# Encoder layer: attention and pooling mix, projection, gated feed-forward, Strassen-style products

A Trainium2 kernel in Tile, and a series of changes to it. Each change is traced through the code, then its result is given.

The fp32 operands of each product are split into a rounded high part and a remainder (`split`), and TensorE, scheduled by hand in program order, multiplies the parts into PSUM banks of one tag `ps` with eight slots. The feed-forward block runs seven-product block multiplication: `Factors` loads the weight blocks, builds all but one of their sums by accumulating DMAs on the gpsimd queue, and rounds each into a pair of `w4` tiles ahead of use. `h_sums` builds the matching activation sums in the `h` tiles of `sums_pool`, one slot per tag. Sums of the down-projection weights are built in DRAM mostly by paced DMAs (`more_sums`) and read later by `first_right`. All semaphores come from tracked tile accesses; `issue_after` only adds queue order.

## The inputs

The reference program's inputs, by name, type and shape:

~~~text
x: float32 [1, 512, 2048]
pre_mix_g: float32 [1, 2048]
w_in: float32 [1, 2048, 4096]
rel_bias: float32 [1, 8, 257]
pool_w: float32 [1, 4, 256, 256]
pool_scale: float32 [1, 1024]
w_o: float32 [1, 2048, 2048]
post_mix_g: float32 [1, 2048]
pre_ffn_g: float32 [1, 2048]
w_up: float32 [1, 2048, 11264]
conv_w: float32 [1, 3, 11264]
conv_b: float32 [1, 11264]
w_down: float32 [1, 5632, 2048]
post_ffn_g: float32 [1, 2048]
~~~

## The kernel

This version passes the check below. Parts that the changes do not touch are left out, as marked.

~~~python
import math
from contextlib import ExitStack, nullcontext
import concourse.bass as bass
import concourse.tile as tile
from concourse import mybir
from concourse._compat import with_exitstack
from concourse.masks import make_identity
F32 = mybir.dt.float32
F32R = mybir.dt.float32r
AF = mybir.ActivationFunctionType
ALU = mybir.AluOpType
AX = mybir.AxisListType
P = 128
S = 512
D = 2048
NT = S // P
KD = D // P
CHUNK = 64
HEADS = 8
DH = 128
ATTN = HEADS * DH
WINDOWS = (2, 4, 8, 16)
F = 5632
KF = F // P
EPS = 1e-6
WARM = 9
NU = KF // 2
PLAIN = 1
CU = 4
AHEAD = 3
SCALE = 1.0 / math.sqrt(DH)
PAD = 16
WIDE = S + 64
V_PREMIX = 0
V_PREFFN = V_PREMIX + KD
V_PSCALE = V_PREFFN + KD
V_CONV = V_PSCALE + 8
V_ALL = V_CONV + 4 * 2 * KF
def f32(ap):
    return ap.bitcast(F32)
def rows(w, r0, c0, a, b):
    return w[r0:r0 + a * P, c0:c0 + b].rearrange("(a p) c -> p a c", p=P)
class Weights:
    def __init__(self, specs, load, made, ahead, raws):
        self.specs, self.load, self.made, self.ahead, self.tiles, self.used = specs, load, made, ahead, [], 0
        self.limit, self.raws, self.loaded = len(specs), raws, []
    def prefetch(self, n=None):
        self.prefetch_to(self.used + (self.ahead if n is None else n))
    def prefetch_to(self, upto):
        upto = min(self.limit, upto)
        while len(self.tiles) < upto:
            while len(self.loaded) < min(self.limit, len(self.tiles) + 1 + self.raws):
                self.loaded.append(self.load(*self.specs[len(self.loaded)]))
            self.tiles.append(self.made(*self.loaded[len(self.tiles)]))
    def get(self, name, ahead=None):
        assert self.specs[self.used][0] == name, (self.specs[self.used][0], name)
        self.used += 1
        self.prefetch(0)
        self.prefetch(ahead)
        tile_, self.tiles[self.used - 1] = self.tiles[self.used - 1], None
        return tile_
@with_exitstack
def encoder_layer(ctx: ExitStack, tc: tile.TileContext, x, xT, vecs, rel, post_mix, post_ffn,
                  w_qk, w_v, w_u, pool_w, w_o, w_up, w_down, out):
    nc = tc.nc
    ctx.enter_context(tc.manual_schedule(engines={mybir.EngineType.PE}))
    const = ctx.enter_context(tc.tile_pool(name="const", bufs=1))
    phase = ctx.enter_context(ExitStack())
    big = phase.enter_context(tc.tile_pool(name="big", bufs=1))
    mixing = ctx.enter_context(ExitStack())
    psum = ctx.enter_context(tc.tile_pool(name="psum", bufs=8, space=bass.MemoryType.PSUM))
    dram = ctx.enter_context(tc.tile_pool(name="dram", bufs=1, space=bass.MemoryType.DRAM))
    def place(pool, n):
        pool.tile([P, n // 4], F32, tag="place", bufs=1, name="place")
    place(const, 96)
    def bank(name):
        return psum.tile([P, 512], F32, tag="ps", name=name)
    def acc8(name, which, dt=F32):
        return acc.tile([P, 2048], dt, tag="acc" + which, bufs=2, name=name)
    def raw4(name):
        return big.tile([P, 1024], F32, tag="raw", bufs=5, name=name)
    def w4(name):
        return big.tile([P, 1024], F32R, tag="w4", bufs=8, name=name)
    vec = const.tile([P, V_ALL], F32, name="vec")
    nc.sync.dma_start(vec[:, :V_CONV], vecs[:, :V_CONV])
    ident = const.tile([P, P], F32, name="ident")
    make_identity(nc, ident)
    ones = const.tile([P, 1], F32, name="ones")
    nc.vector.memset(ones, 1.0)
    early = const.tile([P, P], F32, name="early")
    nc.vector.memset(early, 0.0)
    table = const.tile([P, 1], F32, name="table")
    nc.scalar.activation(table, ones, AF.Copy)
    mhalf = const.tile([P, NT], F32, name="mhalf")
    nc.vector.memset(mhalf, -0.5)
# ... lines 96 to 98 left out
    def col(v, i):
        return vec[:, v + i:v + i + 1]
    def split(hi, lo, src, scale=None):
        if scale is None:
            rounded = nc.scalar.activation(hi, src, AF.Copy)
            rest = nc.vector.tensor_sub(lo, src, f32(hi))
        else:
            rounded = nc.scalar.activation(hi, src, AF.Copy, scale=scale)
            rest = nc.vector.scalar_tensor_tensor(lo, src, scale, f32(hi), op0=ALU.mult, op1=ALU.subtract)
        split.last, split.rest = rounded.ins, rest.ins
        return rounded.ins
    def load_w(name, src, a, b):
# ... lines 111 to 115 left out
        return name, raw, n, a
    def round_w(name, raw, n, a):
        hi, lo = w4(name + "h"), w4(name + "l")
        split(hi[:, :n], lo[:, :n], raw[:, :n])
        return tuple(v[:, :n].rearrange("p (a b) -> p a b", a=a) for v in (hi, lo))
    def mm3(ps, l, r, first, last, onto=False):
        nc.tensor.matmul(ps, l[0], r[0], start=first, stop=False, skip_group_check=onto)
        low = ps if len(r[1].shape) == 2 else ps.rearrange("p (a b) -> p a b", a=2)
        nc.tensor.matmul(low, l[0], r[1], start=False, stop=False, skip_group_check=onto)
        nc.tensor.matmul(ps, l[1], r[0], start=False, stop=last, skip_group_check=onto)
    def mm2(ps, w, pairs, fresh, turned):
        def wide(kb, last):
            nc.tensor.matmul(ps, w[0][:, kb], pairs[kb][0], start=fresh and not kb, stop=last,
                             skip_group_check=not fresh)
        def narrow(kb, last):
            pair, hi = pairs[kb]
            sl = slice(hi * pair.shape[-1] // 2, (hi + 1) * pair.shape[-1] // 2)
# ... lines 133 to 138 left out
    def new_pair(name, a, b):
        return big.tile([P, 2, a, b], F32R, tag="hT", bufs=4, name=name)
    AT = (1, 0), (2, 3)
    def new_gT():
        return [big.tile([P, 4, 4, S // 2], F32R, tag="hT", bufs=4, name=f"gT{i}") for i in range(4)]
    def g_half(gT, kb, t):
        return tuple(gT[kb // 4][:, kb % 4, at, :] for at in AT[t])
# ... lines 146 to 151 left out
    def g_tokens(gT, kb, t):
        return tuple(v[:, t % 2 * P:(t % 2 + 1) * P] for v in g_half(gT, kb, t // 2))
# ... lines 154 to 156 left out
    def two(v):
        return v.rearrange("p (a b) -> p a b", a=2)
    def part(w, *idx):
        return tuple(v[(slice(None),) + idx] for v in w)
# ... lines 161 to 169 left out
    def qk_specs(h):
        return [[(f"{what}{h}_{i}", w_qk[h, n, i], 8, P) for i in range(2)] for n, what in enumerate("qk")]
    VORDER = tuple(range(8)), (4, 5, 6, 7, 0, 1, 2, 3)
    def v_specs(i):
        return [(f"v{i}_{c}", w_v[i, c], 2, 512) for c in VORDER[i]]
    def u_specs(j):
        return [(f"u{j}_{i}", w_u[j, i], 8, P) for i in range(2)]
    def pm_spec(g):
        return [(f"pm{g}", pool_w[g].rearrange("(a p) c -> p a c", p=P), 2, 256)]
    WO = 1, 2, 5, 3, 6, 7, 4
    wo_sum = {i: [dram.tile([P, 8, 512], F32, name=f"wt{i}{cc}") for cc in range(2)] for i in (5, 6, 7, 4)}
# ... lines 181 to 183 left out
    def wo_specs(i, cc):
        whole = wo_sum[i][cc] if i in wo_sum else wo_block(cc, *{1: (0, 0), 2: (1, 0), 3: (1, 1)}[i])
        parts = [slice(2 * k, 2 * k + 2) for k in range(4)]
        return [(f"wo{i}_{cc}_{k}", whole[:, sl, :], 2, 512)
                for k, sl in enumerate(parts)]
    def first_block(cc, j, l):
        cs = slice(l * D // 2 + cc * S, l * D // 2 + (cc + 1) * S)
        return w_down[:2 * P * CU, cs].rearrange("(u j p) n -> p u j n", j=2, p=P)[:, :, j, :]
    READY = (0, 1), (1, 1), (0, 2)
    ready_w = {at: [dram.tile([P, CU, S], F32, name=f"rw{at[0]}{at[1]}{p}") for p in "hl"] for at in READY}
    ready_parts = [(at, j) for at in READY for j in range(2)]
    specs = v_specs(0)
    FIRST_PART = len(specs)
# ... lines 197 to 213 left out
    first_sum = {i: [dram.tile([P, CU, S], F32, name=f"t{i}{cc}") for cc in range(2)] for i in (5, 7, 6, 4)}
    def sums_in_dram():
        def pace():
            v = const.tile([P, 1], F32, tag="pace", bufs=4, name="pace")
            with tc.issue_after(split.rest):
                nc.vector.memset(v, 0.0)
            return nc.gpsimd.memset(v, 1.0).ins
        def copy(dest, source):
            if more_sums.paced:
                with tc.issue_after(pace()):
                    nc.gpsimd.dma_start(dest, source)
                return
            with tc.issue_after(load_w.last):
                nc.sync.dma_start(dest, source)
        def add(dest, source):
            with tc.issue_after(pace()) if more_sums.paced else nullcontext():
                nc.gpsimd.dma_start(dest, source, accum_op=ALU.add)
# ... lines 231 to 245 left out
    sums_step = sums_in_dram()
    def more_sums(n):
        for _ in range(n):
            next(sums_step, None)
    more_sums.paced = True
    RR = const.tile([P, 2, S], F32, name="RR")
    R, ssum = RR[:, 0, :], RR[:, 1, :]
    rt = const.tile([P, NT], F32, name="rt")
    T = S // 2
    hsum, early_x, mixing_w = (ctx.enter_context(ExitStack()) for _ in range(3))
    place(hsum.enter_context(tc.tile_pool(name="place_ph", bufs=1, side="right")), 224)
    ph = hsum.enter_context(tc.tile_pool(name="ph", bufs=1, side="right", reuse_waits="tile"))
    px = early_x.enter_context(tc.tile_pool(name="px", bufs=1, reuse_waits="tile"))
    ms = {i: ph.tile([P, 8, 2, T], F32R, tag=f"s{i}", name=f"s{i}") for i in (5, 3, 6)}
    xt = {q: px.tile([P, 4, S], F32, tag=f"x{q}", name=f"xT{q}") for q in (2, 3, 0, 1)}
# ... lines 261 to 283 left out
    zqk = [dram.tile([P, 2, S], F32, name=f"zqk{h}") for h in range(HEADS)]
    vd = [dram.tile([P, NT, 512], F32, name=f"vd{i}") for i in range(2)]
    pooled = dram.tile([P, 6, S], F32, name="pooled")
# ... lines 287 to 308 left out
    def scaled(q):
        for kb in range(4 * q, 4 * q + 4):
            v = xt[q][:, kb % 4, :]
            with tc.issue_after(last_split):
                if kb == 8:
                    nc.scalar.activation(ssum, v, AF.Square)
                else:
                    sq = px.tile([P, S], F32, tag="sq", bufs=2, name="sq")
# ... lines 317 to 321 left out
    def x_sums():
        for i in range(2):
            yield from scaled(2 + i)
            yield from scaled(i)
            a11, a21, a12, a22 = (xt[2 * k + i][:, :, t * T:(t + 1) * T] for k in range(2) for t in range(2))
            def keep(n, v):
                split(*(ms[n][:, 4 * i:4 * i + 4, p, :] for p in range(2)), v)
            nc.vector.tensor_sub(a22, a22, a21)
# ... lines 330 to 337 left out
    class Pairs:
        RAW, AHEAD = 8, 4
# ... lines 340 to 347 left out
        def load(self, k, i):
            def raw(what, tile_, m, kh):
                load_w.last = nc.sync.dma_start(tile_, w_qk[k + 1, m, kh]).ins
                self.raw[k, what] = tile_
            if i == 1:
                raw("x", raw4("wx") if not k else p0.tile([P, 1024], F32, tag="wx", bufs=3, name="wx"), 0, 0)
                raw("w", raw4("ww"), 1, 0)
            elif i == 2:
                raw("z", raw4("wz"), 0, 1)
            elif i == 5:
                raw("y", raw4("wy") if k else p0.tile([P, 1024], F32, tag="wx", bufs=3, name="wy"), 1, 1)
        def make(self, k, i):
# ... lines 360 to 374 left out
            self.made.append(tuple(v.rearrange("p (a b) -> p a b", a=8) for v in (hi, lo)))
        def prefetch(self, n):
            if n <= 0:
                return
            while self.loaded < min(len(self.order), self.used + n + self.RAW - self.AHEAD):
                self.load(*self.order[self.loaded])
                self.loaded += 1
            while len(self.made) < min(len(self.order), self.used + n):
                self.make(*self.order[len(self.made)])
            over = self.used + n - len(self.order)
            if over > 0:
                weights.prefetch_to(FIRST_PART + 1 + over)
        def get(self):
            while self.order[self.used][0] is None:
                self.used += 1
            self.used += 1
            self.prefetch(self.AHEAD)
            v, self.made[self.used - 1] = self.made[self.used - 1], None
            return v
# ... lines 394 to 396 left out
    for n, _ in enumerate(v_steps(0, psv)):
# ... lines 398 to 401 left out
        if n == 9:
# ... lines 403 to 405 left out
            p0 = mixing_w.enter_context(tc.tile_pool(name="p0", bufs=1, reuse_waits="tile"))
# ... lines 407 to 409 left out
    def z_tile():
        return p0.tile([P, 2, S], F32, tag="z", bufs=2, name="z")
# ... lines 412 to 417 left out
    BANK = {1: "a", 6: "a", 7: "a", 4: "a", 5: "g", 3: "g", 2: "d"}
    FIRST = 1, 5, 2
    TURNED = 6, 7, 4
# ... lines 421 to 426 left out
    def qk_tile(tag, n, bufs=1):
        return p0.tile([P, n, 2, T], F32, tag=tag, bufs=bufs, name=tag)
    def whole_of(v):
        return v.rearrange("p a b c -> p (a b c)")
# ... lines 431 to 462 left out
    def restore():
        for i in range(2):
            v = p0.tile([P, 1024], F32, tag="wx", bufs=3, name=f"xr{i}").rearrange("p (a b) -> p a b", a=4)
# ... lines 466 to 489 left out
    acc = mixing.enter_context(tc.tile_pool(name="acc", bufs=1, reuse_waits="tile"))
    mixT = [acc8(f"mixT{i}", "A").rearrange("p (a b) -> p a b", a=4) for i in range(2)]
    def mix(kb):
        return mixT[kb // 4][:, kb % 4, :]
    with tc.tile_pool(name="p1", bufs=2, reuse_waits="tile") as p1:
        def t512(tag, dt=F32, bufs=2):
            return p1.tile([P, S], dt, tag=tag, bufs=bufs, name=tag)
        recip = p1.tile([P, len(WINDOWS), PAD], F32, name="recip", bufs=1)
# ... lines 498 to 501 left out
        for tag, bufs in (("u", 1), ("us", 2)):
            p1.tile([P, WIDE], F32, tag=tag, bufs=bufs, name="place")
        t512("bias", bufs=2)
        for tag, dt in (("zq", F32), ("qkh", F32R), ("qkl", F32R)):
            p1.tile([P, 2, S], dt, tag=tag, bufs=1, name="place")
        pth = p1.tile([P, 1408], F32R, tag="pth", bufs=1, name="pth")
        ptl = p1.tile([P, 1408], F32R, tag="ptl", bufs=1, name="ptl")
        PT_AT, PT_Q = (0, 512, 896, 1152), (0, P, 2 * P, 2 * P)
# ... lines 510 to 513 left out
        def project(name, between=None):
            ps = bank(name)
            for i in range(2):
                if i and between:
                    between()
                w = weights.get(f"{name}_{i}")
                for j in range(8):
                    kb = 8 * i + j
                    mm3(ps, part(w, j), g_both(hT, kb), kb == 0, kb == KD - 1)
            return ps
# ... lines 524 to 527 left out
        def load_z(h):
            state["z", h] = p1.tile([P, 2, S], F32, tag="zq", bufs=1, name="zq")
            with tc.issue_after(load_w.last if h == 1 else restore.last):
                nc.sync.dma_start(state["z", h], zqk[h])
        def ready_head(h):
            v = state.pop(("z", h))
            with tc.issue_after(split.rest):
                nc.vector.tensor_mul(v, v, RR)
            pair = [p1.tile([P, 2, S], F32R, tag="qk" + p, bufs=1, name="qk" + p) for p in "hl"]
            split(*pair, v)
            state["qk", h] = [tuple(p[:, n, :] for p in pair) for n in range(2)]
            if h + 1 < HEADS:
                load_z(h + 1)
        def v_load(i):
            vh, vl = (acc8(f"v{p}{i}", "B", F32R).rearrange("p (a b) -> p a b", a=NT) for p in "hl")
            nc.sync.dma_start(f32(vl), vd[i])
            state["v"] = vh, vl
# ... lines 545 to 549 left out
        def scores(h):
            (q, k), bias = state.pop(("qk", h)), state.pop(("bias", h))
            with tc.issue_after(split.rest):
                nc.vector.memset(bias[:CHUNK, S - CHUNK:], -1e30)
            products = [bank(f"s{h}_{t}") for t in range(1, NT)]
            products = [products[0][:, 256:], *products]
            for t in range(NT):
                m = max(2, t + 1) * P
                sl = slice(t * P, (t + 1) * P)
                mm3(products[t][:, :m], (q[0][:, sl], q[1][:, sl]), (k[0][:, :m], k[1][:, :m]), True, True)
            for t in range(NT):
                n, ps = (t + 1) * P, products[t]
                s = t512("s", bufs=4)
                nc.vector.scalar_tensor_tensor(s[:, :n], ps[:, :n], SCALE, bias[:, S - n:],
                                               op0=ALU.mult, op1=ALU.add)
                nm = p1.tile([P, 1], F32, tag="st", bufs=16, name="nm")
                nc.vector.tensor_reduce(nm, s[:, :n], axis=AX.X, op=ALU.max, negate=True)
                sm = p1.tile([P, 1], F32, tag="st", bufs=16, name="sm")
                nc.scalar.activation(s[:, :n], s[:, :n], AF.Exp, bias=nm, accum_out=sm)
                rs = p1.tile([P, 1], F32, tag="st", bufs=16, name="rs")
                nc.vector.reciprocal(rs, sm)
                nc.vector.tensor_scalar_mul(s[:, :n], s[:, :n], rs)
                state["p", h, t] = s
            if h + 1 < HEADS:
                load_bias(h + 1)
        def turn(h):
            probs = [state.pop(("p", h, t)) for t in range(NT)]
            pts = [bank(f"pt{h}_{k}") for k in range(3)]
            pts = [pts[0], pts[1][:, P:], pts[2][:, 2 * P:], pts[1][:, :P]]
            for k in (0, 1, 3, 2):
                for t in range(k, NT):
                    nc.tensor.transpose(pts[k][:, (t - k) * P:(t - k + 1) * P],
                                        probs[t][:, k * P:(k + 1) * P], ident)
            for k in range(NT):
                n, at = S - k * P, PT_AT[k] + k * P - PT_Q[k]
                split(pth[:, at:at + n], ptl[:, at:at + n], pts[k])
        def values(h):
            ps = bank(f"a{h}")
            d = slice((h % 4) * DH, (h % 4 + 1) * DH)
            for k in range(NT):
                sl = slice(PT_AT[k], PT_AT[k] + S - PT_Q[k])
                mm3(ps[:, PT_Q[k]:], part(state["v"], k, d), (pth[:, sl], ptl[:, sl]), k == 0, k == NT - 1)
            nc.scalar.activation(mix(h), ps, AF.Copy)
        def pool_keep(g, j, ps):
            w = WINDOWS[g]
            u = p1.tile([P, WIDE], F32, tag="u", bufs=1, name="u")[:, :PAD + S]
# ... lines 596 to 598 left out
            while step < w:
                nxt = p1.tile([P, WIDE], F32, tag="us", bufs=2, name="us")[:, :PAD + S]
# ... lines 601 to 604 left out
            edge = p1.tile([P, PAD], F32, tag="uf", bufs=4, name="uf")
# ... lines 606 to 613 left out
        def pool_mix(g, keep_):
            w = weights.get(f"pm{g}")
            d = [state.pop(("pool", g, a)) for a in range(2)]
            for j in range(2):
# ... lines 618 to 620 left out
                keep_(HEADS + 2 * g + j, ps, col(V_PSCALE, 2 * g + j))
        def keep_mix(kb, ps, scale):
            nc.scalar.activation(mix(kb), ps, AF.Copy, scale=scale)
        def spill_mix(kb, ps, scale):
            if kb % 2 == 0:
                state["mx"] = raw4("mx").rearrange("p (a b) -> p a b", a=2)
# ... lines 627 to 633 left out
        for h in range(3):
# ... lines 635 to 642 left out
            if h:
                values(h - 1)
                more_sums(1)
            run(1)
            ready_head(h + 1)
            run(1)
            turn(h)
            if not h:
                v_ready()
        run(1)
        v_spill(1, psv)
        def mid(h):
            def step():
                values(h)
                if h == 2:
                    scores(3)
                elif h + 2 < HEADS:
                    ready_head(h + 2)
                if h == 3:
                    v_load(1)
                more_sums(2 if h in (3, 4) else 1)
            return step
        for j in range(8):
            ps = project(f"u{j}", mid(2 if j == 0 else j + 1) if j not in (1, 7) else None)
            if j == 0:
                ready_head(4)
            if j == 2:
# ... lines 670 to 712 left out
        ONTO = 6, 3, 7, 4
# ... lines 714 to 733 left out
    x2d = [dram.tile([P, D], F32, name=f"x2d{t}") for t in range(2, NT)]
    place(ctx.enter_context(tc.tile_pool(name="place", bufs=1, side="right")), 224)
    summed = ctx.enter_context(ExitStack())
    sums_pool = summed.enter_context(tc.tile_pool(name="ps", bufs=1, side="right", reuse_waits="tile"))
    p3 = mixing.enter_context(tc.tile_pool(name="p3", bufs=1, reuse_waits="tile"))
    def h8(n, name, dt=F32):
        return sums_pool.tile([P, 2048], dt, tag=f"h{n}", name=name)
    if True:
# ... lines 742 to 745 left out
        small = p3.tile([P, 64], F32, name="small")
# ... lines 747 to 760 left out
        def square(v, total):
            junk = p3.tile([P, D // 2], F32, tag="junk", name="junk")
            nc.scalar.activation(junk[:, :v.shape[-1]], v, AF.Square, accum_out=total)
        def scaled(y, l, cs=slice(0, D // 2)):
            g = gain[:, l * D // 2 + cs.start:l * D // 2 + cs.stop]
            nc.vector.tensor_mul(y[:, :, cs], y[:, :, cs], g[:, None, :].to_broadcast([P, 2, cs.stop - cs.start]))
# ... lines 767 to 789 left out
        a22 = wo_left("a22", 1, 1, [acc8(f"a22{p}", "A", F32R).rearrange("p (a b) -> p a b", a=8) for p in "hl"])
        def finish(y, cc, ps, t0, l, at):
            add_out(y, cc, ps)
            for t in range(2):
                square(y[:, t, columns(cc)], ssq[:, t0 + t, at:at + 1])
            scaled(y, l, columns(cc))
        def norm(t0):
            r = rm[:, t0:t0 + 2, :]
            nc.vector.reduce_sum(r[:, :, 0], ssq[:, t0:t0 + 2, :], axis=AX.X)
# ... lines 799 to 802 left out
        def load_x(t, tile_):
            xn[t] = tile_
            nc.sync.dma_start(xn[t], x[t * P:(t + 1) * P, :])
        def x2(t0, y, l, cs):
            for t in range(2):
                v = xn[t0 + t][:, l * D // 2 + cs.start:l * D // 2 + cs.stop]
                nc.vector.scalar_tensor_tensor(v, y[:, t, cs], rm[:, t0 + t, l:l + 1], v, op0=ALU.mult, op1=ALU.add)
        def keep_x(t0, behind=None):
            for t in range(t0, t0 + 2):
                for l in range(2):
                    with tc.issue_after(behind) if behind else nullcontext():
                        square(xn[t][:, l * D // 2:(l + 1) * D // 2], ssq2[:, t, l:l + 1])
                nc.sync.dma_start(x2d[t - 2] if t >= 2 else out[t * P:(t + 1) * P, :], xn[t])
        def norm_x(t0):
            r = rn[:, t0:t0 + 2]
            nc.vector.reduce_sum(r, ssq2[:, t0:t0 + 2, :], axis=AX.X)
            nc.vector.tensor_scalar(r, r, 1.0 / D, EPS, op0=ALU.mult, op1=ALU.add)
            nc.gpsimd.tensor_tensor(r, r, mhalf[:, :2], op=ALU.pow)
        hn, wholes = {}, {}
        def quarter(k, t, i):
            return tuple(hT[2 * k + i][:, :, at, :] for at in AT[t])
        def turn_back(t0, pair, ps):
            for k in range(2):
                kb = 2 * pair + k
                for t in range(2):
                    nc.tensor.matmul(ps[:, k * T + t * P:k * T + (t + 1) * P], hn[t0 + t][:, kb * P:(kb + 1) * P],
                                     ident, start=not k and not t, stop=True, is_transpose=True,
                                     skip_group_check=True)
            v = wholes[pair // 4, t0 // 2]
            for k in range(2):
                kb = 2 * pair + k
                nc.scalar.activation(v[:, kb % 8, :], ps[:, k * T:(k + 1) * T], AF.Copy, scale=col(V_PREFFN, kb))
            if pair % 2:
                i = pair // 2 % 2
                split(*quarter(pair // 4, t0 // 2, i), v[:, 4 * i:4 * i + 4, :])
        def whole_tile(v):
            return v.rearrange("p (a b) -> p a b", a=8)
# ... lines 840 to 868 left out
        def first_half(q):
            for i in range(2):
                turn_back(0, (0, 1, 4, 5, 2, 3, 6, 7)[2 * q + i], wo_banks[4 + (2 * q + i) % 4])
        finish_last(0, wo_product(4, 0, a22, first_half))
        load_x(3, h8(0, "x3"))
        class Factors:
            RAW, AHEAD = 10, 4
            def __init__(self):
                n = 2 * NU - PLAIN
                self.alone, self.open = (1, 2, 3, n - 1), False
                place_of = {1: 0, 6: 8, 2: 2, 7: 10, 5: 4, 4: 12, 3: 6}
                begin = [(0, 1), (1, 1), (0, 2), (2, 1), (1, 2), (3, 1), (2, 2), (3, 2)]
                lone = {5: 0, 3: 2, 6: 4, 7: 6, 4: 8}
                end = [(n - 1, 5), (n - 2, 6), (n - 1, 3), (n - 1, 1), (n - 2, 7), (n - 1, 6), (n - 2, 4),
                       (n - 1, 7), (n - 1, 2), (n - 1, 4)]
                place = {(1, 5): 1, (1, 3): 5, (2, 5): 7, (2, 3): 10, (3, 3): 12, (4, 1): 17}
                order = sorted([(place.get((k, i), 5 * k + at), k, i) for k in range(4) for i, at in lone.items()] +
                               [(place.get((k, i), 18.5 + 7 * (k - 4) + at), k, i) for k in range(4, n) for i, at in place_of.items()])
                self.order = begin + [(k, i) for _, k, i in order if (k, i) not in begin + end] + end
                self.order[8:8] = [("w", q) for q in range(4 * PLAIN)]
                self.raw, self.made, self.loaded, self.used = {}, [], 0, 0
                self.early, self.behind, self.ahead = {}, {}, self.AHEAD - 1
            def block(self, k, m, kh):
                return w_up[(PLAIN + k) // 2, (PLAIN + k) % 2, m, kh]
            def load(self, k, i):
                def raw(what, tile_, m, kh):
                    nc.sync.dma_start(tile_, self.block(k, m, kh))
                    self.raw[k, what] = tile_
                if k == "w":
                    weights.loaded.append(weights.load(*specs[len(weights.loaded)]))
                    return
                if i == 1 and (k, "w") not in self.raw:
                    raw("w" if k in self.alone else "x", raw4("wx") if k < 4 else raw_x("wx"), 0, 0)
                elif i == 5 and k in self.alone[:3]:
                    raw("x", raw_x("wx"), 0, 0)
                    self.add(k, "x", 1, 0)
                elif i == 5 and k == self.alone[-1]:
                    raw("w", raw_x("wx"), 0, 0)
                    raw("x", raw_x("wx"), 1, 0)
                elif i == 3:
                    raw("y", raw4("wy"), 1, 1)
                elif i == 2:
                    raw("z", raw4("wz"), 0, 1)
            def add(self, k, what, m, kh):
                nc.gpsimd.dma_start(self.raw[k, what], self.block(k, m, kh), accum_op=ALU.add)
            def make(self, k, i):
                if k == "w":
                    weights.tiles.append(weights.made(*weights.loaded[len(weights.tiles)]))
                    self.made.append(None)
                elif (k, i) in self.early:
                    self.made.append(self.early.pop((k, i)))
                else:
                    with tc.issue_after(self.behind[k, i]) if (k, i) in self.behind else nullcontext():
                        self.made.append(self.parts(k, i))
            def make_early(self, k, i):
                if (k, i) not in self.order[:len(self.made)]:
                    self.early[k, i] = self.parts(k, i)
            def parts(self, k, i):
                what = {1: "w" if k in self.alone else "x", 3: "y", 7: "y", 2: "z"}.get(i, "x")
                v = self.raw[k, what]
                if (k, i) == (self.alone[-1], 5):
                    nc.vector.tensor_add(v, v, self.raw[k, "w"])
                hi, lo = w4("wfh"), w4("wfl")
                split(hi, lo, v)
                if i == 1 and k not in self.alone:
                    self.add(k, "x", 1, 0)
                elif i == 5:
                    self.add(k, "x", 1, 1)
                elif i == 6:
                    self.add(k, "x", 0, 1)
                elif i == 3:
                    self.add(k, "y", 1, 0)
                return tuple(v.rearrange("p (a b) -> p a b", a=8) for v in (hi, lo))
            def prefetch(self, n):
                ahead = self.used + n + self.RAW - self.AHEAD
                ahead = ahead if self.open else min(ahead, 12)
                while self.loaded < min(len(self.order), ahead) and n > 0:
                    self.load(*self.order[self.loaded])
                    self.loaded += 1
                while len(self.made) < min(len(self.order), self.used + n):
                    self.make(*self.order[len(self.made)])
            def get(self):
                self.used += 1
                self.prefetch(0)
                self.prefetch(self.ahead if self.open else min(self.AHEAD - 1, 9 - self.used))
                v, self.made[self.used - 1] = self.made[self.used - 1], None
                return v
        factors = Factors()
        ps4 = wo_product(4, 1, a22, lambda q: factors.prefetch(q + 1))
        finish_last(1, ps4)
        norm(2)
        x2(2, y21, 0, whole)
        x2(2, y22, 1, whole)
        keep_x(2)
        norm_x(2)
        for t in range(2, 4):
            hn[t] = acc8(f"hn{t}", "A")
        for l in range(2):
            cs = slice(l * D // 2, (l + 1) * D // 2)
            nc.scalar.activation(hn[2][:, cs], xn[2][:, cs], AF.Copy, scale=rn[:, 2:3])
            nc.vector.tensor_scalar_mul(hn[3][:, cs], xn[3][:, cs], rn[:, 3:4])
        for k in range(2):
            wholes[k, 1] = whole_tile(h8(2 + k, f"a2{k + 1}"))
    NC = (NU - 2) // CU
    H, C = S // 2, D // 2
    gd = [[dram.tile([P, CU, 2, H], F32, name=f"gd{c}_{i}") for i in range(2)] for c in range(NC)]
    gd_last = [dram.tile([P, 2, S], F32, name=f"gd{u}") for u in (NU - 2, NU - 1)]
    sums = {n: dram.tile([2 * P, C], F32, name=f"sum{n}") for n in ("11", "12", "21", "22")}
    pr = None
    later, turns = {}, {}
    def right_tile(tag, name, dt=F32R):
        n = turns[tag] = turns.get(tag, -1) + 1
        if later and n % (2 + LATER[tag]) >= 2:
            return later[tag](name, dt)
        return pr.tile([P, CU, S], dt, tag=tag, bufs=2, name=name)
    LATER = {"raw1": 1, "wh": 2, "wl": 1}
    def raw1(name, dt=F32):
        return right_tile("raw1", name, dt)
    def right(c, cc):
        def load(j, l):
            b = later["raw2"](f"b{j}{l}") if j else raw1(f"b{j}{l}")
            r, cs = 256 * CU * c, slice(l * C + cc * S, l * C + (cc + 1) * S)
            nc.sync.dma_start(b, w_down[r:r + 256 * CU, cs].rearrange(
                "(u j p) n -> p u j n", j=2, p=P)[:, :, j, :])
            return b
        b = {}
        order = yield
        while True:
            i = order
            if (c, (cc, i)) in ready_first:
                hi, lo = right_tile("wh", "bh"), right_tile("wl", "bl")
                for v, source in zip((hi, lo), ready_w[cc, i]):
                    with tc.issue_after(first_right.part) if first_right.part else nullcontext():
                        first_right.part = nc.gpsimd.dma_start(v, source.bitcast(F32R)).ins
                order = yield hi, lo
                continue
            if c == 0:
                v = first_right(cc, i, raw1 if (ORDER0.index((cc, i)) - len(ready_first)) % 5 < 3 else later["raw2"])
            else:
                for jl in {1: (11, 12), 6: (22,), 2: (21,)}.get(i, ()):
                    b[jl] = load(jl // 10 - 1, jl % 10 - 1)
                if i == 5:
                    nc.vector.tensor_add(b[11], b[11], b[12])
                if i == 7:
                    nc.vector.tensor_add(b[12], b[22], b[12])
                if i == 6:
                    nc.vector.tensor_add(b[11], b[11], b[22])
                if i == 4:
                    nc.vector.tensor_add(b[21], b[21], b[11])
                v = b[{1: 11, 5: 11, 7: 12, 6: 11, 2: 21, 3: 22, 4: 21}[i]]
            hi, lo = right_tile("wh", "bh"), right_tile("wl", "bl")
            split(hi, lo, v)
            order = yield hi, lo
    def first_right(cc, i, ring):
        v = ring(f"t{i}")
        source = first_sum[i][cc] if i in first_sum else first_block(cc, *{2: (1, 0), 3: (1, 1)}[i])
        with tc.issue_after(first_right.last) if first_right.last else nullcontext():
            first_right.last = nc.sync.dma_start(v, source).ins
        return v
    first_right.last = first_right.part = None
    ready_first = [(0, at) for at in READY]
    ORDER = 1, 5, 6, 3, 7, 2, 4
    ORDER0 = tuple((cc, i) for i in (1, 2, 5, 6, 3, 7, 4) for cc in range(2))
    CHAIN = {1: "a", 6: "a", 7: "a", 4: "a", 5: "g", 3: "g", 2: "d"}
    ENDS = {2: "11", 3: "12", 7: "22", 4: "21"}
# ... lines 1034 to 1043 left out
    def keep_product(c, cc, i):
        ps = chains[cc, CHAIN[i]]
        def copied():
            v = later["part"]("part")
            for t in range(2):
# ... lines 1049 to 1078 left out
    def flat(v):
        return v.rearrange("p a b -> p (a b)")
    if True:
# ... lines 1082 to 1094 left out
        def gate(u, z):
            if u == NU - 1:
                a = raw1("ca")[:, :2, :]
            else:
                a = two(holder("zc")[1])
            for j in range(2):
                taps(z[:, j, :], 2 * u + j, a[:, j, :])
            nc.scalar.activation(flat(a), flat(a), AF.Gelu_apprx_tanh)
            return a
# ... lines 1104 to 1118 left out
        def plain_z(ps):
            z = new_z()
            for j, sign in enumerate((1.0, -1.0)):
                nc.scalar.activation(z[:, j, :], ps[j], AF.Copy, scale=sign)
            return z
        T = S // 2
# ... lines 1125 to 1134 left out
        def h_sums():
            def keep(n, i, at, v):
                hs.setdefault(n, {})[i] = h8(at, f"h{n}{i}", F32R).rearrange("p (a b c) -> p a b c", a=4, b=2)
                split(*(hs[n][i][:, :, p, :] for p in range(2)), v)
            halves = [[wholes[k, t][:, 4 * i:4 * i + 4, :] for k in range(2) for t in range(2)] for i in range(2)]
            for i, (a11, a21, a12, a22) in enumerate(halves):
                nc.vector.tensor_sub(a22, a22, a21)
                keep(5, i, (1, 0)[i], a22)
                nc.vector.tensor_sub(a21, a11, a21)
                nc.vector.scalar_tensor_tensor(a22, a22, -1.0, a11, op0=ALU.mult, op1=ALU.subtract)
                keep(6, i, (4, 5)[i], a22)
            factors.make_early(1, 5)
            for i, (a11, a21, a12, a22) in enumerate(halves):
                nc.vector.scalar_tensor_tensor(a12, a22, -1.0, a12, op0=ALU.mult, op1=ALU.subtract)
            for i in range(2):
                split(*quarter(0, 1, i), halves[i][1])
            for i in range(2):
                keep(3, i, (3, 2)[i], halves[i][2])
                if not i:
                    factors.make_early(0, 6)
        banks, gates = {}, {}
        zs = {}
        def pair_tile(tag, n, bufs=1):
            return p3.tile([P, n, 2, T], F32, tag=tag, bufs=bufs, name=tag)
        def wide(v):
            return v.rearrange("p a b c -> p (a b c)")
        def keep(k, i):
            if i == 1:
                banks[k, "d"] = bank(f"qd_{k}")
                keep.copied = nc.scalar.activation(banks[k, "d"], banks[k, "a"], AF.Copy).ins
            elif i == 2:
                v, d = first_parts[:, k % 4, :], banks.pop((k, "d"))
                zs[k, "1"] = v
                nc.scalar.activation(v, d[:, :T], AF.Copy)
                nc.vector.tensor_add(v, d[:, T:], v)
            elif i in (5, 3) and k < 4:
                return
            elif i == 5:
                zs[k, "5"] = raw_x("zb")[:, :S] if k == end else holder("m8")[1]
                nc.scalar.activation(zs[k, "5"], banks[k, "g"], AF.Copy)
            elif i == 6:
                m = raw_x("zm") if k == end else holder("m8")[2]
                zs[k, "m"] = m.rearrange("p (a b c) -> p a b c", a=2, b=2)
                v = wide(zs[k, "m"][:, :1])
                keep.copied = nc.scalar.activation(v, banks[k, "a"], AF.Copy).ins
                nc.vector.tensor_add(v, banks[k, "g"] if k < 4 else banks.pop((k, "g")), v)
                if k < 4:
                    nc.vector.tensor_add(v, banks.pop((k, "e")), v)
            elif i == 7:
                v = wide(zs[k, "m"][:, 1:])
                keep.copied = nc.scalar.activation(v, banks[k, "a"], AF.Copy).ins
                nc.vector.tensor_add(v, banks.pop((k, "g")) if k < 4 else zs.pop((k, "5")), v)
            elif i == 4:
                keep_all(k)
# ... lines 1189 to 1202 left out
        def seven(k, i):
            w = factors.get()
            at = "e" if i == 3 and k < 4 else BANK[i]
            fresh = i in (1, 5) or at == "e"
            if fresh:
                banks[k, at] = bank(f"q{at}_{k}")
            mm2(banks[k, at], w, [h_factor(i, kb) for kb in range(8)], fresh, i in TURNED)
# ... lines 1210 to 1215 left out
        first_parts = p3.tile([P, 4, T], F32, tag="junk", name="first_parts")
# ... lines 1217 to 1220 left out
        def turn(*which):
            for pair in which:
                turn_back(2, pair, bank(f"xt{pair}"))
        for k, i in factors.order[:7]:
            start(k, i)
        turn(0, 1)
        behind_h = [(split.last, split.rest)]
        start(3, 2)
        turn(2, 3)
        behind_h.append((split.last, split.rest))
        factors.open = True
        turn(4, 5)
        ups = [bank(f"up0_{j}") for j in range(2)]
        for q in range(4):
            factors.used += 1
            factors.prefetch(0)
            with ExitStack() as behind_split:
                for ins in behind_h[q] if q < 2 else ():
                    behind_split.enter_context(tc.issue_after(ins))
                factors.prefetch((1, 2, 3, factors.AHEAD)[q])
            w = weights.get(f"w00_{q}", 0)
            for kb in range(4 * q, 4 * q + 4):
                for j in range(2):
                    mm3(ups[j], part(w, j, slice(kb % 4 * P, (kb % 4 + 1) * P)), g_both(hT, kb),
                        kb == 0, kb == KD - 1)
            more_sums(1)
            if not q:
                turn(6, 7)
            if q == 1:
                factors.make_early(0, 5)
                factors.make_early(0, 3)
                h_sums()
        first_z = plain_z(ups)
        rights, firsts = [right(0, cc) for cc in range(2)], []
        for r in rights:
            next(r)
        def next_first():
            cc, i = ORDER0[len(firsts)]
            r = rights[cc].send(i)
            firsts.append((firsts[0][0] if firsts else first_left(), r))
        for k, i in factors.order[8 + 4 * PLAIN:]:
            seven(k, i)
            keep(k, i)
            if (k, i) == (0, 6):
                factors.behind[0, 4], factors.ahead = keep.copied, factors.AHEAD
                with tc.issue_after(keep.copied):
                    gates[0] = gate(0, first_z)
            if (k, i) in ((2, 7), (5, 1)):
                u, z = zs.pop("late")
                with tc.issue_after(keep.copied):
                    gates[u] = gate(u, z)
            if (k, i) == (end, 6):
                summed.close()
                pr = ctx.enter_context(tc.tile_pool(name="pr", bufs=2, side="right", reuse_waits="tile"))
# ... lines 1275 to 1282 left out
    with tc.tile_pool(name="p4", bufs=2, reuse_waits="tile") as p4:
        def ring(tag, shape, n):
            return lambda name, dt=F32: p4.tile([P, *shape], dt, tag=tag, bufs=n, name=name)
# ... lines 1286 to 1297 left out
        def left(c):
            def load(i):
                g = half_g(f"gc{i}")
                nc.sync.dma_start(g, gd[c][i])
                return [g[:, :, j, :] for j in range(2)]
# ... lines 1303 to 1305 left out
            while True:
# ... lines 1307 to 1320 left out
                i = yield hi, lo
        def factors():
            for c in range(NC):
                ls, made = left(c), {}
# ... lines 1325 to 1397 left out
        def piece(tag, bufs, n=S):
            return p4.tile([P, n], F32, tag=tag, bufs=bufs, name=tag)
        parts, scaled, ssqs, befores = [[] for _ in range(NT)], [[] for _ in range(NT)], {}, {}
        def last(t, cols):
            ps = bank(f"yl{t}")[:, :cols.stop - cols.start]
            for i in range(2):
# ... lines 1404 to 1460 left out
def kernel(x, pre_mix_g, w_in, rel_bias, pool_w, pool_scale, w_o, post_mix_g,
# ... lines 1462 to 1469 left out
    def cols(v):
        return v.reshape(-1, P).T
# ... lines 1472 to 1489 left out
    for name, a in ins.items():
        a = np.ascontiguousarray(a)
        arrays[f"in_{name}"] = a
        aps.append(nc.dram_tensor(f"in_{name}", a.shape, mybir.dt.from_np(a.dtype), kind="ExternalInput").ap())
    out = nc.dram_tensor("out_0", (S, D), F32, kind="ExternalOutput").ap()
# ... lines 1495 to 1499 left out
~~~

## The check

Each version is built for the chip and then run in the instruction-level simulator with its race detector on. The run must end, and the outputs must be finite and agree with the reference within bounds. A version can fail by a data race (a PSUM bank conflict among them), a semaphore race, a deadlock, NaN or inf, wrong values, a read of memory that it has not written, or a refusal by the build. The simulator fills memory that was never written with NaN and refuses most reads of bytes that still belong to an earlier tile. Tile gives a tile its slot at its first write; tiles of one tag take their slots in the order in which the code first writes them, while other ready work may be reordered; a deadlock over slots is found when the kernel is built.

## Change 1, to the kernel above

~~~diff
--- before.py
+++ after.py
@@ -881,13 +881,12 @@
                 lone = {5: 0, 3: 2, 6: 4, 7: 6, 4: 8}
                 end = [(n - 1, 5), (n - 2, 6), (n - 1, 3), (n - 1, 1), (n - 2, 7), (n - 1, 6), (n - 2, 4),
                        (n - 1, 7), (n - 1, 2), (n - 1, 4)]
-                place = {(1, 5): 1, (1, 3): 5, (2, 5): 7, (2, 3): 10, (3, 3): 12, (4, 1): 17}
-                order = sorted([(place.get((k, i), 5 * k + at), k, i) for k in range(4) for i, at in lone.items()] +
-                               [(place.get((k, i), 18.5 + 7 * (k - 4) + at), k, i) for k in range(4, n) for i, at in place_of.items()])
+                order = sorted([({(1, 5): 1, (2, 5): 1.5}.get((k, i), 5 * k + at), k, i) for k in range(4) for i, at in lone.items()] +
+                               [(18.5 + 7 * (k - 4) + at, k, i) for k in range(4, n) for i, at in place_of.items()])
                 self.order = begin + [(k, i) for _, k, i in order if (k, i) not in begin + end] + end
                 self.order[8:8] = [("w", q) for q in range(4 * PLAIN)]
                 self.raw, self.made, self.loaded, self.used = {}, [], 0, 0
-                self.early, self.behind, self.ahead = {}, {}, self.AHEAD - 1
+                self.early = {}
             def block(self, k, m, kh):
                 return w_up[(PLAIN + k) // 2, (PLAIN + k) % 2, m, kh]
             def load(self, k, i):
@@ -918,11 +917,7 @@
                 elif (k, i) in self.early:
                     self.made.append(self.early.pop((k, i)))
                 else:
-                    with tc.issue_after(self.behind[k, i]) if (k, i) in self.behind else nullcontext():
-                        self.made.append(self.parts(k, i))
-            def make_early(self, k, i):
-                if (k, i) not in self.order[:len(self.made)]:
-                    self.early[k, i] = self.parts(k, i)
+                    self.made.append(self.parts(k, i))
             def parts(self, k, i):
                 what = {1: "w" if k in self.alone else "x", 3: "y", 7: "y", 2: "z"}.get(i, "x")
                 v = self.raw[k, what]
@@ -950,7 +945,7 @@
             def get(self):
                 self.used += 1
                 self.prefetch(0)
-                self.prefetch(self.ahead if self.open else min(self.AHEAD - 1, 9 - self.used))
+                self.prefetch(self.AHEAD if self.open else self.AHEAD - 1)
                 v, self.made[self.used - 1] = self.made[self.used - 1], None
                 return v
         factors = Factors()
@@ -965,8 +960,8 @@
             hn[t] = acc8(f"hn{t}", "A")
         for l in range(2):
             cs = slice(l * D // 2, (l + 1) * D // 2)
-            nc.scalar.activation(hn[2][:, cs], xn[2][:, cs], AF.Copy, scale=rn[:, 2:3])
-            nc.vector.tensor_scalar_mul(hn[3][:, cs], xn[3][:, cs], rn[:, 3:4])
+            for t in range(2, 4):
+                nc.vector.tensor_scalar_mul(hn[t][:, cs], xn[t][:, cs], rn[:, t:t + 1])
         for k in range(2):
             wholes[k, 1] = whole_tile(h8(2 + k, f"a2{k + 1}"))
     NC = (NU - 2) // CU
@@ -1021,9 +1016,11 @@
             order = yield hi, lo
     def first_right(cc, i, ring):
         v = ring(f"t{i}")
-        source = first_sum[i][cc] if i in first_sum else first_block(cc, *{2: (1, 0), 3: (1, 1)}[i])
+        source = first_sum[6 if i == 4 else i][cc] if i in (4, *first_sum) else first_block(cc, *{2: (1, 0), 3: (1, 1)}[i])
         with tc.issue_after(first_right.last) if first_right.last else nullcontext():
             first_right.last = nc.sync.dma_start(v, source).ins
+        if i == 4:
+            nc.gpsimd.dma_start(v, first_block(cc, 1, 0), accum_op=ALU.add)
         return v
     first_right.last = first_right.part = None
     ready_first = [(0, at) for at in READY]
@@ -1143,15 +1140,12 @@
                 nc.vector.tensor_sub(a21, a11, a21)
                 nc.vector.scalar_tensor_tensor(a22, a22, -1.0, a11, op0=ALU.mult, op1=ALU.subtract)
                 keep(6, i, (4, 5)[i], a22)
-            factors.make_early(1, 5)
             for i, (a11, a21, a12, a22) in enumerate(halves):
                 nc.vector.scalar_tensor_tensor(a12, a22, -1.0, a12, op0=ALU.mult, op1=ALU.subtract)
             for i in range(2):
                 split(*quarter(0, 1, i), halves[i][1])
             for i in range(2):
                 keep(3, i, (3, 2)[i], halves[i][2])
-                if not i:
-                    factors.make_early(0, 6)
         banks, gates = {}, {}
         zs = {}
         def pair_tile(tag, n, bufs=1):
@@ -1247,8 +1241,7 @@
             if not q:
                 turn(6, 7)
             if q == 1:
-                factors.make_early(0, 5)
-                factors.make_early(0, 3)
+                factors.early[0, 3] = factors.parts(0, 3)
                 h_sums()
         first_z = plain_z(ups)
         rights, firsts = [right(0, cc) for cc in range(2)], []
@@ -1262,7 +1255,6 @@
             seven(k, i)
             keep(k, i)
             if (k, i) == (0, 6):
-                factors.behind[0, 4], factors.ahead = keep.copied, factors.AHEAD
                 with tc.issue_after(keep.copied):
                     gates[0] = gate(0, first_z)
             if (k, i) in ((2, 7), (5, 1)):
~~~

This change reorders the products in `Factors`, makes only `(0, 3)` early, drops `behind` and the reduced lookahead, moves the `hn[2]` scaling to the vector engine, and rebuilds `first_right`'s fourth operand by an accumulating DMA. Two things are to be checked: whether the `w4` slots and `ps` banks come free in the new order, and whether `first_sum[6][cc]` plus `first_block(cc, 1, 0)` equals `first_sum[4][cc]`.

`w4` has `bufs=8`, four hi/lo pairs. Behind the four "w" entries, indices 8 to 11, the order now runs `(0, 5)`, `(1, 5)`, `(2, 5)`, `(0, 3)`, `(0, 6)`. The load for `(0, 3)`, index 15, falls inside 9 + 1 + 6 = 16 at `q` 0. At `q` 1 it takes a pair early; `q` 2 and 3 make indices 12 to 14. The four pairs held are the next four products, and the pair for `(0, 6)` comes free with product `(0, 5)`. Banks: four `qa`, three `qg` and `qe_0` make eight once `plain_z` has read `ups`. `keep` frees `qe_0` at `(0, 6)` and `qg_0` at `(0, 7)`, before `(1, 3)` opens `qe_1`.

In `right`, operand 6 is `b[11]` after both additions, and operand 4 is `b[21]` plus that. `first_block(cc, 1, 0)` is block 21, which product 2 loads; `first_sum[6][cc]` is what product 6 loads. The Trainium skill's page "DMA: Bandwidth & Descriptors" assigns accumulation to GpSimd and requires a wait on the earlier DMA. Both DMAs write the tracked `v`, which gives that wait, and `split` reads `v` afterwards.

Verdict: it passes the check.

Result: the version passed the check.

## Change 2, on top of change 1

~~~diff
--- before.py
+++ after.py
@@ -1,5 +1,5 @@
 import math
-from contextlib import ExitStack, nullcontext
+from contextlib import ExitStack, contextmanager, nullcontext
 import concourse.bass as bass
 import concourse.tile as tile
 from concourse import mybir
@@ -77,6 +77,12 @@
         return psum.tile([P, 512], F32, tag="ps", name=name)
     def acc8(name, which, dt=F32):
         return acc.tile([P, 2048], dt, tag="acc" + which, bufs=2, name=name)
+    @contextmanager
+    def behind_all(instructions):
+        with ExitStack() as stack:
+            for ins in instructions:
+                stack.enter_context(tc.issue_after(ins))
+            yield
     def raw4(name):
         return big.tile([P, 1024], F32, tag="raw", bufs=5, name=name)
     def w4(name):
@@ -881,12 +887,12 @@
                 lone = {5: 0, 3: 2, 6: 4, 7: 6, 4: 8}
                 end = [(n - 1, 5), (n - 2, 6), (n - 1, 3), (n - 1, 1), (n - 2, 7), (n - 1, 6), (n - 2, 4),
                        (n - 1, 7), (n - 1, 2), (n - 1, 4)]
-                order = sorted([({(1, 5): 1, (2, 5): 1.5}.get((k, i), 5 * k + at), k, i) for k in range(4) for i, at in lone.items()] +
+                order = sorted([({(1, 5): 1, (2, 5): 12.5}.get((k, i), 5 * k + at), k, i) for k in range(4) for i, at in lone.items()] +
                                [(18.5 + 7 * (k - 4) + at, k, i) for k in range(4, n) for i, at in place_of.items()])
                 self.order = begin + [(k, i) for _, k, i in order if (k, i) not in begin + end] + end
                 self.order[8:8] = [("w", q) for q in range(4 * PLAIN)]
                 self.raw, self.made, self.loaded, self.used = {}, [], 0, 0
-                self.early = {}
+                self.early, self.behind = {}, {}
             def block(self, k, m, kh):
                 return w_up[(PLAIN + k) // 2, (PLAIN + k) % 2, m, kh]
             def load(self, k, i):
@@ -917,7 +923,8 @@
                 elif (k, i) in self.early:
                     self.made.append(self.early.pop((k, i)))
                 else:
-                    self.made.append(self.parts(k, i))
+                    with behind_all(self.behind.get((k, i), ())):
+                        self.made.append(self.parts(k, i))
             def parts(self, k, i):
                 what = {1: "w" if k in self.alone else "x", 3: "y", 7: "y", 2: "z"}.get(i, "x")
                 v = self.raw[k, what]
@@ -945,7 +952,7 @@
             def get(self):
                 self.used += 1
                 self.prefetch(0)
-                self.prefetch(self.AHEAD if self.open else self.AHEAD - 1)
+                self.prefetch(self.AHEAD if self.open else min(self.AHEAD - 1, 9 - self.used))
                 v, self.made[self.used - 1] = self.made[self.used - 1], None
                 return v
         factors = Factors()
@@ -960,8 +967,8 @@
             hn[t] = acc8(f"hn{t}", "A")
         for l in range(2):
             cs = slice(l * D // 2, (l + 1) * D // 2)
-            for t in range(2, 4):
-                nc.vector.tensor_scalar_mul(hn[t][:, cs], xn[t][:, cs], rn[:, t:t + 1])
+            nc.scalar.activation(hn[2][:, cs], xn[2][:, cs], AF.Copy, scale=rn[:, 2:3])
+            nc.vector.tensor_scalar_mul(hn[3][:, cs], xn[3][:, cs], rn[:, 3:4])
         for k in range(2):
             wholes[k, 1] = whole_tile(h8(2 + k, f"a2{k + 1}"))
     NC = (NU - 2) // CU
@@ -1016,11 +1023,9 @@
             order = yield hi, lo
     def first_right(cc, i, ring):
         v = ring(f"t{i}")
-        source = first_sum[6 if i == 4 else i][cc] if i in (4, *first_sum) else first_block(cc, *{2: (1, 0), 3: (1, 1)}[i])
+        source = first_sum[i][cc] if i in first_sum else first_block(cc, *{2: (1, 0), 3: (1, 1)}[i])
         with tc.issue_after(first_right.last) if first_right.last else nullcontext():
             first_right.last = nc.sync.dma_start(v, source).ins
-        if i == 4:
-            nc.gpsimd.dma_start(v, first_block(cc, 1, 0), accum_op=ALU.add)
         return v
     first_right.last = first_right.part = None
     ready_first = [(0, at) for at in READY]
@@ -1137,15 +1142,16 @@
             for i, (a11, a21, a12, a22) in enumerate(halves):
                 nc.vector.tensor_sub(a22, a22, a21)
                 keep(5, i, (1, 0)[i], a22)
+                nc.vector.scalar_tensor_tensor(a22, a22, -1.0, a11, op0=ALU.mult, op1=ALU.subtract)
+                nc.vector.scalar_tensor_tensor(a12, a22, -1.0, a12, op0=ALU.mult, op1=ALU.subtract)
                 nc.vector.tensor_sub(a21, a11, a21)
-                nc.vector.scalar_tensor_tensor(a22, a22, -1.0, a11, op0=ALU.mult, op1=ALU.subtract)
-                keep(6, i, (4, 5)[i], a22)
-            for i, (a11, a21, a12, a22) in enumerate(halves):
-                nc.vector.scalar_tensor_tensor(a12, a22, -1.0, a12, op0=ALU.mult, op1=ALU.subtract)
-            for i in range(2):
-                split(*quarter(0, 1, i), halves[i][1])
-            for i in range(2):
-                keep(3, i, (3, 2)[i], halves[i][2])
+                keep(3, i, (4, 5)[i], a12)
+            with behind_all((split.last, split.rest)):
+                for i in range(2):
+                    split(*quarter(0, 1, i), halves[i][1])
+                for i in range(2):
+                    keep(6, i, (2, 3)[i], halves[i][3])
+            return split.last, split.rest
         banks, gates = {}, {}
         zs = {}
         def pair_tile(tag, n, bufs=1):
@@ -1242,7 +1248,7 @@
                 turn(6, 7)
             if q == 1:
                 factors.early[0, 3] = factors.parts(0, 3)
-                h_sums()
+                factors.behind[0, 6] = h_sums()
         first_z = plain_z(ups)
         rights, firsts = [right(0, cc) for cc in range(2)], []
         for r in rights:
~~~

This change reorders `h_sums`, gives `hs[3]` tags `h4` and `h5` and `hs[6]` tags `h2` and `h3`, queues splits through `behind_all`, moves `(2, 5)` later, and reads `first_sum[4]` directly. Two things are to be checked: whether `factors.behind[0, 6]` is set before `(0, 6)` is made, and whether each slot `keep(6, ...)` writes is released by its earlier tile before that first write.

Before `open`, `min(self.AHEAD - 1, 9 - self.used)` stops making at nine entries. At `q` 0 and 1 the prefetches reach 10 and 12, so past `begin` only the four "w" entries and the early `(0, 3)` are made when `h_sums()` returns. `(0, 6)` is index 15, made at `q` 3, where the prefetch reaches 16. `factors.behind[0, 6]` is therefore set in time, and it names instructions already traced.

`h8` draws from `sums_pool`, one slot per tag. `a21` holds `h2` and `a22`, which is `wholes[1, 1]`, holds `h3`. `keep(6, 0, ...)` writes `h2`: the last reads of `a21` are the two quarter splits before it, so that slot comes free. `keep(6, 1, ...)` writes `h3`, and its source `halves[1][3]` is the second half of `a22` itself.

Its rounding copy cannot make its first write until `a22` releases `h3`. `a22` cannot release `h3` until that copy and the subtract after it have read it. One slot, one holder, and the waiter is one of the holder's last readers. `(0, 6)` never gets `hs[6]`, and `behind` queues its weight split behind the same copy; TensorE stops in program order, raw tiles stay held, and the five `raw` slots fill as well.

Verdict: it deadlocks.

Result: the version deadlocked.

~~~text
DeadlockException: Deadlock detected!
Tile wz_5916 (needed by I-5917, InstDMACopy from kernel.py::900) is waiting for a slot of tag 'raw' of pool 'big' (bufs=5); all of that tag's slots are held by wx_5150, wy_5500, wy_5547, wy_5652, wy_5810.
Tile h61_5614 (needed by I-5615, InstActivation from kernel.py::109) is waiting for a slot of tag 'h3' of pool 'ps' (bufs=1); all of that tag's slots are held by a22_5257.
If the tiles on a line above must be live at the same time, raise bufs= for their tag or give some of them another tag.
  line 1493, in kernel: with tile.TileContext(nc) as tc:
~~~

## Change 3, on top of change 1

~~~diff
--- before.py
+++ after.py
@@ -885,8 +885,7 @@
                                [(18.5 + 7 * (k - 4) + at, k, i) for k in range(4, n) for i, at in place_of.items()])
                 self.order = begin + [(k, i) for _, k, i in order if (k, i) not in begin + end] + end
                 self.order[8:8] = [("w", q) for q in range(4 * PLAIN)]
-                self.raw, self.made, self.loaded, self.used = {}, [], 0, 0
-                self.early = {}
+                self.raw, self.made, self.loaded, self.used, self.early, self.behind = {}, [], 0, 0, {}, {}
             def block(self, k, m, kh):
                 return w_up[(PLAIN + k) // 2, (PLAIN + k) % 2, m, kh]
             def load(self, k, i):
@@ -945,7 +944,7 @@
             def get(self):
                 self.used += 1
                 self.prefetch(0)
-                self.prefetch(self.AHEAD if self.open else self.AHEAD - 1)
+                self.prefetch(self.AHEAD if self.open else min(self.AHEAD - 1, 9 - self.used))
                 v, self.made[self.used - 1] = self.made[self.used - 1], None
                 return v
         factors = Factors()
@@ -960,8 +959,8 @@
             hn[t] = acc8(f"hn{t}", "A")
         for l in range(2):
             cs = slice(l * D // 2, (l + 1) * D // 2)
-            for t in range(2, 4):
-                nc.vector.tensor_scalar_mul(hn[t][:, cs], xn[t][:, cs], rn[:, t:t + 1])
+            nc.scalar.activation(hn[2][:, cs], xn[2][:, cs], AF.Copy, scale=rn[:, 2:3])
+            nc.vector.tensor_scalar_mul(hn[3][:, cs], xn[3][:, cs], rn[:, 3:4])
         for k in range(2):
             wholes[k, 1] = whole_tile(h8(2 + k, f"a2{k + 1}"))
     NC = (NU - 2) // CU
@@ -1016,11 +1015,9 @@
             order = yield hi, lo
     def first_right(cc, i, ring):
         v = ring(f"t{i}")
-        source = first_sum[6 if i == 4 else i][cc] if i in (4, *first_sum) else first_block(cc, *{2: (1, 0), 3: (1, 1)}[i])
+        source = first_sum[i][cc] if i in first_sum else first_block(cc, *{2: (1, 0), 3: (1, 1)}[i])
         with tc.issue_after(first_right.last) if first_right.last else nullcontext():
             first_right.last = nc.sync.dma_start(v, source).ins
-        if i == 4:
-            nc.gpsimd.dma_start(v, first_block(cc, 1, 0), accum_op=ALU.add)
         return v
     first_right.last = first_right.part = None
     ready_first = [(0, at) for at in READY]
~~~

This change limits `get`'s lookahead to `9 - self.used` before `open`, scales `hn[2]` on the scalar engine, loads `first_right`'s fourth operand directly from `first_sum`, and adds an empty `behind`. Two things are to be checked: whether `first_sum[4][cc]` holds the complete sum when it is loaded, and whether every factor and `w00` weight is still made before its matmuls under the lower limit.

`first_sum` has the keys `(5, 7, 6, 4)`, so the plain test `i in first_sum` selects `first_sum[4][cc]`, the source that the passing kernel above loads for this operand. `sums_in_dram` is untouched and no `more_sums` call moves, so the same steps write that DRAM tile before the load is traced. The tile is tracked, so the load waits for those writers. The accumulating DMA goes with its source; keeping it would have added block 21 twice.

With `9 - self.used`, `get` has made nine entries at `used` 6, 7 and 8: the eight of `begin` and `w00_0`. At `q` 0 `prefetch(1)` reaches 10, `w00_1`; at `q` 1 `prefetch(2)` reaches 12, `w00_3`. Then `(0, 3)` is made early. `q` 2 reaches 14 and `q` 3 reaches 16, so `(0, 5)`, `(1, 5)`, `(2, 5)` and `(0, 3)` fill the four `w4` pairs, and they are the next four products. Every entry exists before its matmuls. `hn[2]` is still `xn[2]` times `rn[:, 2:3]`, and nothing reads `behind`.

Verdict: it passes the check.

Result: the version passed the check.

## Change 4, to the kernel above

~~~diff
--- before.py
+++ after.py
@@ -654,13 +654,13 @@
         def mid(h):
             def step():
                 values(h)
+                more_sums(2 if h in (3, 4) else 1)
                 if h == 2:
                     scores(3)
                 elif h + 2 < HEADS:
                     ready_head(h + 2)
                 if h == 3:
                     v_load(1)
-                more_sums(2 if h in (3, 4) else 1)
             return step
         for j in range(8):
             ps = project(f"u{j}", mid(2 if j == 0 else j + 1) if j not in (1, 7) else None)
@@ -825,9 +825,8 @@
             for k in range(2):
                 kb = 2 * pair + k
                 for t in range(2):
-                    nc.tensor.matmul(ps[:, k * T + t * P:k * T + (t + 1) * P], hn[t0 + t][:, kb * P:(kb + 1) * P],
-                                     ident, start=not k and not t, stop=True, is_transpose=True,
-                                     skip_group_check=True)
+                    nc.tensor.transpose(ps[:, k * T + t * P:k * T + (t + 1) * P],
+                                        hn[t0 + t][:, kb * P:(kb + 1) * P], ident)
             v = wholes[pair // 4, t0 // 2]
             for k in range(2):
                 kb = 2 * pair + k
~~~

This change calls `more_sums` right after `values(h)` in `mid` and replaces the flagged transposing matmul in `turn_back` with `nc.tensor.transpose`. Two things are to be checked: whether the four transposes into one `ps` bank leave each other's columns intact under the default flags, and whether the paced DMAs, now issued behind an earlier `split.rest`, can proceed without a cycle over the `pace` slots.

The four calls in `turn_back` write columns 0-127, 128-255, 256-383 and 384-511 of one bank. `turn` packs default transposes into banks that earlier matmuls filled, so each default call carries its own start. By the Trainium skill's page "PSUM — Partial Sum Buffer", a start clears the bank's written-bits and not its data, so the columns survive. The paced DMAs wait on a `split.rest` already traced, and only two memsets touch each `pace` tile, so its four slots return.

The bits left behind differ. Each start clears all 512, and its fp32 transpose sets only its own 128, so a turned bank ends with bits in columns 384 to 511 alone; the old flags left all 512 set. `wo_banks[4]` to `wo_banks[7]` go back to tag `ps` in that state, free while `ps4` still accumulates.

The feed-forward products draw from those slots. `keep` fills `bank(f"qd_{k}")` by a ScalarE copy of product 1, which sets no bits, and `seven` runs product 2 onto it with `fresh` false. In a turned slot, columns 0 to 383 are overwritten instead of added to. Product 1 of those columns is lost from `zs[k, "1"]`, and the output is wrong without any refusal.

Verdict: it gives wrong values.

Result: the version gave wrong values.

~~~text
output 0 (1, 512, 2048): relative error 5.584e-02 (under 2e-2 is asked for); farthest at (0, 59, 351): -2.133328914642334 for -7.096006393432617
~~~
